# A change to a kernel

A Trainium2 kernel in raw Bass. Each change is traced through the code before it is run; then its result is given, and at the end why.

## The inputs

From the reference program:

~~~python
D_MODEL = 1024
BATCH = 1
SEQ = 256
DEPTH = 2
CTX_LEN = 256
GRID_W = 64
N_MIXERS = 4
Q_BLOCK = 128
ROPE_THETA = 10000.0
NORM_EPS = 1e-6
N_MOD = 9
D_FF = 2816
NEG_INF = -1e30
DA_QK_DIM = 64
DA_HEADS = D_MODEL // (2 * DA_QK_DIM)
DA_V_DIM = 2 * DA_QK_DIM
DA_QKV = 2 * DA_HEADS * 2 * DA_QK_DIM + DA_HEADS * DA_V_DIM
GA_HEAD_DIM = 128
GA_HEADS = D_MODEL // GA_HEAD_DIM
GA_KV_HEADS = 2
MLA_HEADS = 16
MLA_Q_RANK = 256
MLA_KV_RANK = 128
MLA_NOPE_DIM = 64
MLA_ROPE_DIM = 32
MLA_V_DIM = 64
SWA_HEAD_DIM = 64
SWA_HEADS = D_MODEL // SWA_HEAD_DIM
SWA_KV_HEADS = 2
WINDOW = 128
BAND = Q_BLOCK + 2 * WINDOW
ROPE_THETA_2 = 500000.0
ROPE_DIM = 16
DSA_HEADS = 8
DSA_HEAD_DIM = 64
DSA_NOPE_DIM = DSA_HEAD_DIM - ROPE_DIM
DSA_KV_RANK = 128
DSA_V_DIM = 64
IDX_HEADS = 4
IDX_DIM = 64
INDEX_TOPK = 256
SB_HEADS = 8
SB_HEAD_DIM = 64
ML_HEADS = 4
ML_HEAD_DIM = 128
ML_CHUNK = 64
ML_CONV = 4
N_BRANCHES = 3
BRANCH_WIDTH = 512
DSA_Q_WIDTH = DSA_HEADS * DSA_HEAD_DIM
def setup_inputs(seed=0):
    out = dict(first_inputs(seed))
    for name, value in second_inputs(seed + 1).items():
        if name != "x":
            out[name + "_2"] = value
    return out
def setup_inputs(seed=0):
    import zlib
    import numpy as np
    out = dict(_drawn_inputs(seed))
    spreads = {}
    factors = {'da_subln': 4.095,
     'ga_q_norm': 8.0,
     'ga_k_norm': 8.0,
     'dsa_kv_norm_w_2': 8.0,
     'ml_i_bias_2': 182.065,
     'ml_f_bias_2': 3.047,
     'ml_norm_w_2': 8.0,
     'norm_w_2': 4.714,
     'final_norm_w_2': 22.691}
    for name, (base, spread) in spreads.items():
        noise = np.random.default_rng([zlib.crc32(name.encode()), seed]).standard_normal(out[name].shape)
        drawn = base * np.exp(spread * noise) if base else spread * noise
        out[name] = __import__('jax').numpy.asarray(drawn.astype(out[name].dtype))
    for name, factor in factors.items():
        out[name] = (out[name] * factor).astype(out[name].dtype)
    return out
~~~

## The kernel

This version passes the check below. Parts that the changes do not touch are left out, as marked.

~~~python
from contextlib import ExitStack
import math
import numpy as np
import concourse.bass as bass
from concourse import mybir
F32 = mybir.dt.float32
F32R = mybir.dt.float32r
ACT = mybir.ActivationFunctionType
ALU = mybir.AluOpType
AX = mybir.AxisListType
P = 128
D = 1024
KC = D // P
S = 256
TT = 2 * S
# ... lines 16 to 71 left out
HALF_SLOT = [n for n, k in enumerate(KINDS) if k == "w" for _ in range(2)]
# ... lines 73 to 99 left out
def program(nc, wk, x_in, cols_in, crow_in, tabs_in, htabs_in, trig_in, uk_in, uv_in, out):
    with ExitStack() as ctx:
        def sem(name):
            return ctx.enter_context(nc.semaphore(name))
# ... lines 104 to 114 left out
        hT = place("fixed", "hT", KC * TT)
# ... lines 116 to 136 left out
        yT = place("mixer", "yT", KC * TT)
        sq = place("mixer", "sq", KC * TT)
# ... lines 139 to 168 left out
        at["sq2"] = at["rows"]
        sq2 = place("sq2", "sq2", KC * S)
# ... lines 171 to 196 left out
        acc_step = sem("acc_step")
        crow_ready = sem("crow_ready")
        condb_ready = sem("condb_ready")
        x_ready = sem("x_ready")
        pmod_done = sem("pmod_done")
        const_ready = sem("const_ready")
        htabs_ready = sem("htabs_ready")
        trig_ready = sem("trig_ready")
        uw_ready = sem("uw_ready")
        a_free = sem("a_free")
        v_free = sem("v_free")
        v_done = sem("v_done")
        cond_ready = sem("cond_ready")
        mod_ready = sem("mod_ready")
        gate_ready = sem("gate_ready")
        sq_ready = sem("sq_ready")
        ss_done = sem("ss_done")
        rstd_ready = sem("rstd_ready")
        t_ready = sem("t_ready")
        u_ready = sem("u_ready")
        ulo_ready = sem("ulo_ready")
        hhi_ready = sem("hhi_ready")
        hlo_ready = sem("hlo_ready")
        y_done = sem("y_done")
# ... lines 221 to 226 stand in the diff
        hr_ready = sem("hr_ready")
        hn_ready = sem("hn_ready")
        s_full = sem("s_full")
        max_ready = sem("max_ready")
        e_ready = sem("e_ready")
        p_ready = sem("p_ready")
        pt_full = sem("pt_full")
        pt_ready = sem("pt_ready")
        o_done = sem("o_done")
        o_free = sem("o_free")
        ohi_ready = sem("ohi_ready")
        olo_ready = sem("olo_ready")
        lam_sum = sem("lam_sum")
        lam_ready = sem("lam_ready")
        act_step = sem("act_step")
        dve_step = sem("dve_step")
        b2 = {k: sem("b2_" + k) for k in (
            "ckvt_done", "ckvt_ready", "gates_ready", "gateT_done", "gcol_ready", "iwT_ready", "iwT_done",
            "o_pair", "br_ready", "brhi_ready", "brlo_ready", "z_full", "soft", "gate_soft",
            "sp", "cum", "lga", "a_ready", "ms_full", "mdist", "mw", "msw", "mo_done", "mo_free", "mx", "mln_var",
            "mln_rstd", "mh_ready", "mt_done", "conv", "qk_silu", "qabs", "idx_done", "mixed", "mixhi", "mixlo")}
        out_done = sem("out_done")
        def tab(name, a=0, b=None):
            n = TAB_AT[name]
            if name in TABS:
                return tabs[:, n + a:n + (TABS[name] if b is None else b)]
            return htabs[:, n + a:n + (HTABS[name] if b is None else b)]
# ... lines 254 to 275 left out
        block = ctx.enter_context(nc.Block())
        @block.sync
        def _(sp):
            sp.dma_start(cols[:, 0:NCOLS], cols_in).then_inc(const_ready, 16)
            sp.dma_start(condb[:, :], crow_in).then_inc(crow_ready, 16)
            n = 0
            def load(count):
                nonlocal n
                for _ in range(count):
                    if n >= NRING:
                        before = n - NRING
                        if KINDS[before] == "w":
                            sp.wait_ge(wlo_ready, 2 * NTH_OF_KIND[before])
                        elif KINDS[before] == "p":
                            sp.wait_ge(pmod_done, NTH_OF_KIND[before])
                        else:
                            sp.wait_ge(acc_ready, NTH_OF_KIND[before])
                    sp.dma_start(ringed(n, 0, SLOT), wk[n * P:(n + 1) * P, :]).then_inc(w_ready[n % NRING], 16)
                    n += 1
            load(2)
            sp.dma_start(tabs[:, :], tabs_in).then_inc(const_ready, 16)
            load(2)
            sp.dma_start(hT[:, :], x_in).then_inc(x_ready, 16)
            load(len(FIRST) - 4 + NRING)
            sp.dma_start(trig[:, :], trig_in[0]).then_inc(trig_ready, 16)
            load(FT + FT // 2 + ADA_BY[0] - FIRST_A + 16)
            sp.wait_ge(rope_ready, 16)
            sp.dma_start(trig[:, :], trig_in[1]).then_inc(trig_ready, 16)
            load(2 * (FT + FT // 2) + ADA_BY[2] - ADA_BY[0] + 10)
            sp.wait_ge(acc_ready, len(ADA_JOBS))
            sp.dma_start(htabs[:, :], htabs_in).then_inc(htabs_ready, 16)
            sp.wait_ge(rope_ready, 26)
            sp.dma_start(trig[:, :], trig_in[2]).then_inc(trig_ready, 16)
            load(FT + FT // 2 - 4 + 8)
            for lay in range(DEPTH):
# ... lines 311 to 317 stand in the diff
            assert n == NSLOTS
            sp.wait_ge(t_ready, T_READY_END)
            sp.dma_start(out, uT[:, 0:KC * S]).then_inc(out_done, 16)
            sp.wait_ge(out_done, 16)
        @block.tensor
        def _(pe):
            mm = nc.tensor.matmul
            H = a = v = parts = norms = 0
            sq_seen = ulo_seen = y_seen = h_seen = 0
            rots = hss = units = ofree = hids = 0
            o_seen = 0
            def three(bank, hi, lo, x_hi, x_lo, first, last):
                mm(bank, hi, x_hi, start=first, stop=False)
                mm(bank, hi, x_lo, start=False, stop=False)
                return mm(bank, lo, x_hi, start=False, stop=last)
            def weights(h):
                pe.wait_ge(wlo_ready, h + 1)
            def bank_a():
                nonlocal a
                if a >= 2:
                    pe.wait_ge(a_free, a - 1)
                a += 1
                return bankA[(a - 1) % 2]
            def bank_v():
                nonlocal v
                if v >= 2:
                    pe.wait_ge(v_free, v - 1)
                v += 1
                return bankV[(v - 1) % 2]
            def column(bank, T, xh, xl, stride, ready=None, seen=0, per=1):
                nonlocal H
                for k in range(KC):
                    if ready is not None:
                        pe.wait_ge(ready, seen - (KC - 1 - k) * per)
# ... lines 352 to 356 left out
            def two_columns(banks, T, xh, xl, stride, ready, seen, per=1):
                nonlocal H
                weights(H + 1)
                for k in range(KC):
                    pe.wait_ge(ready, seen - (KC - 1 - k) * per)
# ... lines 362 to 368 left out
            def shifts(s):
                pe.wait_ge(w_ready[PE_SLOT[s] % NRING], 16 * (PE_SLOT[s] // NRING + 1))
                for t in range(2):
                    to = 2 * (2 * s + t)
                    for k in range(KC):
                        at_k = (2 * k + t) * P
                        last = mm(bankM[:, to:to + 2], ringed(PE_SLOT[s], at_k, at_k + P), cond[:, 2 * k:2 * k + 2],
                                  start=k == 0, stop=k == KC - 1)
                last.then_inc(pmod_done, 1)
            def norm_term(c, T, ready, seen, src=sq, stride=TT):
# ... lines 379 to 381 left out
                pe.wait_ge(ready, seen + c + 1)
# ... lines 383 to 387 left out
            def norm_sum(T, ready, seen, src=sq, stride=TT):
                for c in range(KC):
                    norm_term(c, T, ready, seen, src, stride)
# ... lines 391 to 397 left out
            def ffn_out(T):
# ... lines 399 to 404 left out
                for j in range(FT - NW):
                    weights(H + j)
                    pe.wait_ge(hlo_ready, hids + j + 1)
                    for m in range(KC):
                        if j == 0:
# ... lines 410 to 413 left out
                            elif OUT_BANK[m] in (2, 3):
                                pe.wait_ge(v_free, v - 3 + OUT_BANK[m])
# ... lines 416 to 515 left out
            for sub in range(6):
# ... lines 517 to 560 left out
                else:
# ... lines 562 to 564 left out
                    for t in range(10):
# ... lines 566 to 570 left out
                        mm(ps[6 + t % 2][:, 0:w], tab("ones"), sq[:, n:n + w],
# ... lines 572 to 593 left out
            for lay in range(DEPTH):
                norm_sum(S, sq_ready, sq_seen, src=sq2, stride=S)
# ... lines 596 to 658 left out
                for h in range(DSA_HEADS):
                    pe.wait_ge(o_free, ofree - DSA_HEADS + h + 1)
                    if h == 0:
                        pe.wait_ge(v_free, v)
# ... lines 663 to 674 left out
                def sb_first(h):
                    n = 8 * lay + h
                    if n >= 2:
                        pe.wait_ge(b2["sp"], n - 1)
# ... lines 679 to 682 left out
                def sb_second(h):
# ... lines 684 to 687 left out
                    pe.wait_ge(b2["sp"], n + 1)
# ... lines 689 to 762 left out
            norm_sum(S, sq_ready, sq_seen, src=sq2, stride=S)
            assert H == HALVES
        @block.scalar
        def _(act):
            f = nc.scalar.activation
            H = K = a = v = parts = 0
            steps = norms = 0
            t_seen = h_seen = hid = mid = units = ofree = o_n = 0
            eps = col("eps")
            def step(ins):
                nonlocal steps
                ins.then_inc(act_step, 1)
                steps += 1
                act.wait_ge(act_step, steps)
            def rms_inverse(dst, src, count):
                step(f(dst, src, ACT.Ln, bias=eps, scale=1.0 / count))
                return f(dst, dst, ACT.Exp, scale=-0.5)
            def high():
                nonlocal K
                if K < HALVES:
                    n = HALF_SLOT[K]
                    act.wait_ge(w_ready[n % NRING], 16 * (n // NRING + 1))
                    f(half_hi(K, 0, HALF), ringed(n, K % 2 * HALF, (K % 2 + 1) * HALF), ACT.Copy).then_inc(whi_ready, 1)
                    K += 1
            def used():
                nonlocal H
# ... lines 789 to 798 stand in the diff
                nc.scalar.preload_act_table_set("natural_log_exp_and_others")
            def norm(T):
                nonlocal norms
                norms += 1
                act.wait_ge(ss_done, norms)
                rms_inverse(rstd[:, 0:T], bankN[:, 0:T], D).then_inc(rstd_ready, 1)
            def modulate(sub, T):
                nonlocal t_seen
                for c in range(KC):
                    for s in range(T // S):
                        t_seen += 1
                        act.wait_ge(t_ready, t_seen)
                        piece = slice(c * TT + s * S, c * TT + (s + 1) * S)
                        f(u_hi[:, piece], uT[:, piece], ACT.Identity,
                          bias=modt[:, sub * 48 + 2 * c + s:sub * 48 + 2 * c + s + 1]).then_inc(u_ready, 1)
            def ffn(T, nth):
                nonlocal a, v, hid
                nc.scalar.preload_act_table_set("silu_and_others")
                def hidden_high(j):
                    nonlocal hid
                    act.wait_ge(v_free, v + j + 1)
                    b = hid % NH * TT
                    f(h_hi[:, b:b + T], hidden[:, j * T:(j + 1) * T], ACT.Copy).then_inc(hhi_ready, 1)
                    hid += 1
                for j in range(FT):
# ... lines 824 to 836 left out
                for m in range(KC):
                    act.wait_ge(y_copied, nth * KC + m + 1)
                    f(sq[:, m * TT:m * TT + T], yT[:, m * TT:m * TT + T], ACT.Square).then_inc(ysq_ready, 1)
# ... lines 840 to 857 left out
            def y_tiles(T):
                def one(m, bank):
                    f(yT[:, m * TT:m * TT + T], bank[:, 0:T], ACT.Copy)
                    return f(sq[:, m * TT:m * TT + T], bank[:, 0:T], ACT.Square)
# ... lines 862 to 877 left out
                    if u >= 2:
                        act.wait_ge(o_done, units + u - 1)
                    src, dst = specs[u](u % 2, None)
                    f(dst, src, ACT.Copy).then_inc(pt_ready, 1)
                def output(u):
                    nonlocal ofree
                    if (u + 1) % (N // 8):
                        return
                    act.wait_ge(o_done, units + u + 1)
                    ofree += 1
                    heads_out(u // (N // 8), ps[7 if ofree % 2 else 4]).then_inc(o_free, 1)
                for u in range(N + 2):
                    if u < N:
                        exponentials(u)
                    if 1 <= u <= N:
                        turned(u - 1)
                    if u >= 2:
                        output(u - 2)
                units += N
            nc.scalar.preload_act_table_set("silu_and_others")
            act.wait_ge(crow_ready, 16)
            f(condb[:, :], condb[:, :], ACT.Silu).then_inc(condb_ready, 1)
            act.wait_ge(const_ready, 32)
            f(cond[:, :], col("cond", 0, 2 * KC), ACT.Silu).then_inc(cond_ready, 1)
# ... lines 902 to 908 stand in the diff
                    f(small[:, SM_LAM:SM_LAM + 2], ps[7][:, 0:2], ACT.Exp).then_inc(act_step, 1)
                    steps += 1
                norm(T)
                if sub == 0:
                    for _ in range(NW):
                        high()
                modulate(sub, T)
                if sub in FFN_SUBS:
                    ffn(T, FFN_SUBS.index(sub))
                elif sub == 1:
                    tiles(16, lambda m, bank: f(qk[:, m * TT:(m + 1) * TT], bank[:, :], ACT.Copy))
                    for s in range(4):
                        value_tiles(4, lambda t, bank, s=s: f(
                            mix[:, DA_V_AT + t * D + s * 256:DA_V_AT + t * D + (s + 1) * 256], bank[:, 0:256], ACT.Copy))
                    v += 16
                    specs = []
                    for h, qt, klo in DA_UNITS:
                        def spec(b, i, w=TT - klo):
                            if i is None:
                                return ps[5 + b][:, 0:w], mix[:, DA_PT + b * 512:DA_PT + b * 512 + w]
                            n = DA_PROB + b * 1024 + i * 512
                            return ps[2 * b + i][:, 0:w], mix[:, n:n + w]
                        specs.append(spec)
                    def head_out(h, bank):
# ... lines 933 to 948 left out
                else:
                    def qk_tile(t, bank, first=0):
# ... lines 951 to 954 left out
                        return f(sq[:, n:n + w], bank[:, 0:w], ACT.Square)
                    tiles(8, qk_tile)
                    tiles(2, lambda t, bank: qk_tile(t, bank, 8))
                    value_tiles(4, lambda t, bank: f(
                        mix[:, GA_V_AT + t * 256:GA_V_AT + (t + 1) * 256], bank[:, 0:256], ACT.Copy))
                    v += 10
                    for t in range(10):
                        w = S if t < 8 else TT
                        act.wait_ge(hs_done, DA_HEADS + t + 1)
                        if t >= 2:
                            act.wait_ge(hn_ready, DA_HEADS + t - 1)
                        b = (t % 2) * TT
                        rms_inverse(hr[:, b:b + w], ps[6 + t % 2][:, 0:w], GA_HD).then_inc(hr_ready, 1)
                    specs = []
                    for h, qt, klo in GA_UNITS:
                        def spec(b, i):
                            if i is None:
                                return ps[5 + b][:, :], mix[:, GA_PT + b * 512:GA_PT + (b + 1) * 512]
                            return ps[2 * b][:, :], mix[:, GA_PROB + b * 512:GA_PROB + (b + 1) * 512]
                        specs.append(spec)
                    def head_out(h, bank):
                        f(u_hi[:, h * TT:h * TT + S], bank[:, 0:S], ACT.Copy)
                        return f(uT[:, h * TT:h * TT + S], bank[:, 0:S], ACT.Copy)
                    softmax_units(specs, 1, GA_HD ** -0.5, head_out)
                    y_tiles(S)
                norm(T)
                if sub in FFN_SUBS:
# ... lines 982 to 993 stand in the diff
                    act.wait_ge(t_ready, t_seen)
                    f(tile(uh2, c), tile(t2, c), ACT.Copy).then_inc(u_ready, 1)
                def ckv_krope(t, bank):
                    if t:
                        return f(kr[:, :], bank[:, 0:S], ACT.Copy)
                    f(ckv[:, :], bank[:, 0:S], ACT.Copy)
                    return f(tile(zt, 0), bank[:, 0:S], ACT.Square)
                tiles(2, ckv_krope)
                tiles(1, lambda t, bank: f(ik[:, :], bank[:, 0:S], ACT.Copy))
                used()
                def operand(t, bank):
                    if t < 2:
                        return f(tile(iq, t), bank[:, 0:S], ACT.Copy)
                    if t < 6:
                        return f(tile(dq, t - 2), bank[:, 0:S], ACT.Copy, scale=DSA_HD ** -0.5)
                    if t < 10:
                        return f(tile(sbq, t - 6), bank[:, 0:S], ACT.Copy, scale=SB_HD ** -0.5)
                    if t < 14:
                        return f(tile(sbk, t - 10), bank[:, 0:S], ACT.Copy)
                    return f(padded(t - 14, 4, S), bank[:, 0:S], ACT.Copy)
                tiles(22, operand)
                act.wait_ge(v_free, v + 1)
                step(f(rows(0), rows(6), ACT.Abs))
                step(f(rows(0), rows(0), ACT.Exp, scale=-1.0))
# ... lines 1018 to 1045 left out
                for h in range(DSA_HEADS):
                    for qt in range(2):
                        def spec(b, i, nk=P * (qt + 1)):
                            if i is None:
# ... lines 1050 to 1056 left out
                for h in range(SB_HEADS + 1):
                    n = 8 * lay + h
                    if h < SB_HEADS:
                        act.wait_ge(b2["z_full"], n + 1)
                        if h >= 2:
                            act.wait_ge(b2["sp"], n - 1)
# ... lines 1063 to 1066 left out
                        act.wait_ge(b2["lga"], n)
                        f(sx((h - 1) % 2, 2), sx((h - 1) % 2, 2), ACT.Exp).then_inc(b2["a_ready"], 1)
                    if 1 <= h <= 4:
                        branch_high(h - 1)
                act.wait_ge(b2["gcol_ready"], lay + 1)
                f(small[:, SM_LN + 40:SM_LN + 48], small[:, SM_GCOL + 8:SM_GCOL + 16], ACT.Exp,
                  scale=-1.0).then_inc(b2["mx"], 1)
                for h in range(ML_HEADS):
                    act.wait_ge(b2["mdist"], 4 * lay + h + 1)
                    f(sx(h % 2, 2), sx(h % 2, 0), ACT.Exp, scale=-1.0).then_inc(b2["mw"], 1)
                    branch_high(4 + h)
                act.wait_ge(b2["mln_var"], lay + 1)
                rms_inverse(small[:, SM_LN + 24:SM_LN + 32], small[:, SM_LN + 16:SM_LN + 24],
                            ML_HD).then_inc(b2["mln_rstd"], 1)
                for h in range(ML_HEADS):
                    branch_high(8 + h)
                for g in range(BRANCHES):
                    for half in range(4):
                        used()
                        if g == BRANCHES - 1:
                            for m in (2 * half, 2 * half + 1):
                                act.wait_ge(b2["mixed"], KC * lay + m + 1)
                                f(tile(uh2, m), tile(mixed, m), ACT.Copy).then_inc(b2["mixhi"], 1)
                v += 24
                parts += 12
# ... lines 1092 to 1098 stand in the diff
        def _(dve):
            ts, tt, stt = nc.vector.tensor_scalar, nc.vector.tensor_tensor, nc.vector.scalar_tensor_tensor
            H = K = a = v = parts = 0
            steps = norms = 0
            t_n = u_n = rots = hns = units = hids = 0
            adas = ada_halves = o_n = 0
            def mark(ins):
                nonlocal steps
                ins.then_inc(dve_step, 1)
                steps += 1
            def step(ins):
                mark(ins)
                dve.wait_ge(dve_step, steps)
            def scale(sub):
                lay, k = sub // 3, sub % 3
                g = (lay * 6 + 2 * k) * 16
                stt(modA[:, sub * 16:(sub + 1) * 16], modt[:, sub * 48 + 16:sub * 48 + 32], 1.0,
                    col("norm_g", g, 16), ALU.add, ALU.mult).then_inc(mod_ready, 1)
            def gate(sub):
                lay, k = sub // 3, sub % 3
                g = (lay * 6 + 2 * k + 1) * 16
                stt(modC[:, sub * 16:(sub + 1) * 16], modt[:, sub * 48 + 32:sub * 48 + 48], 1.0 if k == 1 else 0.5,
                    col("norm_g", g, 16), ALU.mult, ALU.mult).then_inc(gate_ready, 1)
            def ada_half():
                nonlocal adas, ada_halves
                sub, tile0 = ADA_JOBS[adas]
                slot, t = ADA_SLOT[adas], ada_halves % 2
                dve.wait_ge(w_ready[slot % NRING], 16 * (slot // NRING + 1))
                to = sub * 48 + 2 * (tile0 + t)
                bias = (sub // 3 * 72 + sub % 3 * 24 + tile0 + t) * 2
                for c in range(2):
                    if t == 1:
                        dve.wait_ge(acc_step, 3 * adas + 1 + c)
                    elif adas and c == 0:
                        dve.wait_ge(acc_step, 3 * adas)
                    elif adas:
                        dve.wait_ge(acc_ready, adas)
                    last = nc.vector.tensor_tensor_reduce(
                        waste[:, c * D:(c + 1) * D], ringed(slot, t * D, (t + 1) * D), condb[:, c * D:(c + 1) * D],
                        1.0, col("ada_b", bias + c), ALU.mult, ALU.add, modt[:, to + c:to + c + 1])
                    last.then_inc(acc_ready if (t, c) == (1, 1) else acc_step, 1)
                ada_halves += 1
                adas += t
            def low():
                nonlocal K
                if K < HALVES:
                    dve.wait_ge(whi_ready, K + 1)
                    tt(half_lo(K, 0, HALF), ringed(HALF_SLOT[K], K % 2 * HALF, (K % 2 + 1) * HALF),
                       half_hi(K, 0, HALF).bitcast(F32), ALU.subtract).then_inc(wlo_ready, 1)
                    K += 1
            def pre(sub, T):
                nonlocal norms, t_n, u_n
# ... lines 1151 to 1156 stand in the diff
                    piece = slice(c * TT + s * S, c * TT + (s + 1) * S)
                    shift = modt[:, sub * 48 + 2 * c + s:sub * 48 + 2 * c + s + 1]
                    stt(u_lo[:, piece], uT[:, piece], shift, u_hi[:, piece].bitcast(F32),
                        ALU.add, ALU.subtract).then_inc(ulo_ready, 1)
                behind = 3
                pieces = KC * (T // S)
                for j in range(pieces):
                    c, s = divmod(j, T // S)
                    if j >= behind:
                        low_part(j - behind)
                    n = c * TT + s * S
                    k = sub * 16 + 2 * c + s
                    stt(uT[:, n:n + S], hT[:, n:n + S], modA[:, k:k + 1], rstd[:, s * S:(s + 1) * S],
                        ALU.mult, ALU.mult).then_inc(t_ready, 1)
                    t_n += 1
                    if sub == 0 and j in (4, 7, 10):
                        low()
                for j in range(pieces - behind, pieces):
                    low_part(j)
                u_n += pieces
            def post(sub, T):
                nonlocal norms, t_n
                norms += 1
                dve.wait_ge(rstd_ready, norms)
                dve.wait_ge(gate_ready, sub + 1)
                pieces = [(c, s) for c in range(KC) for s in range(T // S)]
                behind = 2
                for j in range(len(pieces) + behind):
                    if j < len(pieces):
                        c, s = pieces[j]
                        n = c * TT + s * S
                        k = sub * 16 + 2 * c + s
                        stt(yT[:, n:n + S], yT[:, n:n + S], modC[:, k:k + 1], rstd[:, s * S:(s + 1) * S],
                            ALU.mult, ALU.mult).then_inc(t_ready, 1)
                    if j >= behind:
                        c, s = pieces[j - behind]
                        n = c * TT + s * S
# ... lines 1194 to 1201 stand in the diff
                def hidden_low(j):
                    nonlocal hids
                    b = hids % NH * TT
                    dve.wait_ge(hhi_ready, hids + 1)
                    tt(h_lo[:, b:b + T], hidden[:, j * T:(j + 1) * T], h_hi[:, b:b + T].bitcast(F32),
                       ALU.subtract).then_inc(hlo_ready, 1)
                    hids += 1
                for j in range(FT):
                    for _ in range(ADA_IN[nth][j]):
                        ada_half()
                    low()
                    if j == FT - 1:
                        for i in range(NH):
                            hidden_low(i)
                    dve.wait_ge(a_free, a + 1)
                    dve.wait_ge(half_done, H + 2)
                    h = hidden[:, j * T:(j + 1) * T]
                    tt(h, bankV[v % 2][:, 0:T], h, ALU.mult).then_inc(v_free, 1)
                    a, v, H = a + 1, v + 1, H + 2
                    for _ in range(ADA_IN[nth][j]):
                        ada_half()
                    low()
                for j in range(FT - NW):
                    if j % 2:
                        for _ in range(2 * ADA_OUT[nth][j // 2]):
# ... lines 1227 to 1238 left out
                for m in range(KC):
# ... lines 1240 to 1243 left out
                    nc.vector.tensor_copy(yT[:, m * TT:m * TT + T], ps[OUT_BANK[m]][:, 0:T]).then_inc(y_copied, 1)
                dve.wait_ge(y_copied, (nth + 1) * KC)
                low()
            def lows(n):
                nonlocal H, a
                for _ in range(n):
                    low()
                H += n
            def rope(x, cos, sin, scratch):
# ... lines 1253 to 1255 left out
                tt(scratch, bankV[v % 2][:, 0:S], sin, ALU.mult).then_inc(v_free, 1)
                v += 1
                step(tt(x, x, cos, ALU.mult))
                dve.wait_ge(v_free, v)
                tt(x, x, scratch, ALU.add).then_inc(rope_ready, 1)
            def head_norm(x, gain, r):
# ... lines 1262 to 1264 left out
                stt(x, x, gain, r, ALU.mult, ALU.mult).then_inc(hn_ready, 1)
            def softmax_units(specs, ni, scale, mix_lambda=False):
                nonlocal units
                N = len(specs)
                def maxima(u):
# ... lines 1270 to 1273 left out
                    if specs[u][1] is None:
# ... lines 1275 to 1277 left out
                    else:
# ... lines 1279 to 1281 left out
                        mark(nc.vector.tensor_tensor_reduce(dst, src, mask, 1.0, NEG, ALU.add, ALU.max, small[:, k:k + 1]))
                        peak = small[:, k:k + 1]
                    dve.wait_ge(dve_step, steps)
                    ts(small[:, k + 2:k + 2 + ni], peak, -scale, None, ALU.mult).then_inc(max_ready, 1)
                def probabilities(u):
# ... lines 1287 to 1290 left out
                    if mix_lambda:
                        mark(ts(p[0], p[0], small[:, k + 6:k + 7], None, ALU.mult))
                        step(ts(small[:, k + 7:k + 8], small[:, k + 7:k + 8], small[:, SM_NLAM:SM_NLAM + 1], None, ALU.mult))
                        stt(p[0], p[1], small[:, k + 7:k + 8], p[0], ALU.mult, ALU.add).then_inc(p_ready, 1)
                    else:
                        ts(p[0], p[0], small[:, k + 6:k + 7], None, ALU.mult).then_inc(p_ready, 1)
# ... lines 1297 to 1303 left out
            tt(small[:, 0:2], col("lam", 0, 2), col("lam", 2, 2), ALU.mult).then_inc(dve_step, 1)
# ... lines 1305 to 1312 left out
            mark(ts(small[:, SM_SUBG:SM_SUBG + 1], col("subln"), 1.0 - LAMBDA_INIT, None, ALU.mult))
            stt(small[:, SM_NLAM:SM_NLAM + 1], small[:, SM_LAM + 1:SM_LAM + 2], LAMBDA_INIT,
                small[:, SM_LAM:SM_LAM + 1], ALU.subtract, ALU.subtract).then_inc(lam_ready, 1)
            dve.wait_ge(pmod_done, FIRST_P)
            mark(tt(modt[:, 0:4 * FIRST_P], bankM[:, 0:4 * FIRST_P], col("ada_b", 0, 4 * FIRST_P), ALU.add))
            dve.wait_ge(dve_step, steps)
            dve.wait_ge(x_ready, 16)
            for sub in range(6):
# ... lines 1321 to 1324 left out
                elif sub == 1:
# ... lines 1326 to 1344 left out
                    def head_low(h):
# ... lines 1346 to 1349 left out
                        tt(u_lo[:, b], uT[:, b], u_hi[:, b].bitcast(F32), ALU.subtract).then_inc(olo_ready, 1)
# ... lines 1351 to 1358 left out
                else:
# ... lines 1360 to 1371 left out
                    specs = [(lambda b, i: ps[2 * b][:, :], None,
                              lambda b: [mix[:, GA_PROB + b * 512:GA_PROB + (b + 1) * 512]]) for _ in GA_UNITS]
                    softmax_units(specs, 1, GA_HD ** -0.5)
                    for h in range(GA_HEADS):
                        dve.wait_ge(o_free, DA_HEADS + h + 1)
                        b = slice(h * TT, h * TT + S)
                        tt(u_lo[:, b], uT[:, b], u_hi[:, b].bitcast(F32), ALU.subtract).then_inc(olo_ready, 1)
# ... lines 1379 to 1381 left out
                if sub in FFN_SUBS:
                    for _ in range(NW - 1):
                        low()
            for lay in range(DEPTH):
# ... lines 1386 to 1393 left out
                for c in range(KC + behind):
                    if c < KC:
                        stt(tile(t2, c), tile(hT, c), col("norm2", lay * KC + c),
                            rstd[:, 0:S], ALU.mult, ALU.mult).then_inc(t_ready, 1)
                        t_n += 1
                    if c >= behind:
                        u_n += 1
                        dve.wait_ge(u_ready, u_n)
                        tt(tile(ul2, c - behind), tile(t2, c - behind), tile(uh2, c - behind).bitcast(F32),
# ... lines 1403 to 1411 left out
                mark(ts(rows(1), gate_rows("ml_i"), gate_bias("ml_i"), None, ALU.add))
                ts(rows(6), gate_rows("ml_f"), gate_bias("ml_f"), None, ALU.add).then_inc(v_free, 1)
# ... lines 1414 to 1425 left out
                step(stt(rows(6), rows(6), 0.0, rows(0), ALU.min, ALU.subtract))
                step(nc.vector.tensor_tensor_scan(rows(5), rows(7),
                                                  rows(6), 0.0, ALU.mult, ALU.add))
                step(tt(rows(2), rows(1), rows(5), ALU.subtract))
                step(nc.vector.tensor_tensor_scan(rows(3), rows(2),
                                                  rows(2), 0.0, ALU.max, ALU.max))
                tt(rows(4), rows(5), rows(3),
                   ALU.add).then_inc(b2["gates_ready"], 1)
                dve.wait_ge(b2["iwT_done"], lay + 1)
                step(nc.vector.tensor_copy(iwn[:, :], ps[6][:, 16:24]))
                for qt in range(2):
                    w = P * (qt + 1)
                    sc = score[:, qt * S:qt * S + w]
                    for h in range(IDX_HEADS):
                        dve.wait_ge(b2["idx_done"], 8 * lay + 4 * qt + h + 1)
                        dst = sc if h == 0 else tile(tmp, h % 2, 0, w)
                        ts(dst, bankV[v % 2][:, 0:w], 0.0, iwn[:, qt * 4 + h:qt * 4 + h + 1], ALU.max,
                           ALU.mult).then_inc(v_free, 1)
                        v += 1
                        dve.wait_ge(v_free, v)
                        if h:
                            step(tt(sc, sc, dst, ALU.add))
                        lows(1)
                    diag = score[:, qt * S + qt * P:qt * S + w]
                    step(tt(diag, diag, tab("causalfar"), ALU.add))
                dve.wait_ge(b2["gateT_done"], lay + 1)
                nc.vector.tensor_copy(small[:, SM_GCOL:SM_GCOL + 16], ps[6][:, 0:16]).then_inc(b2["gcol_ready"], 1)
                for k in range(8):
# ... lines 1454 to 1456 left out
                    step(ts(tile(conv, k), padded(k, 1, S), taps[0], None, ALU.mult))
                    for j in range(1, ML_TAPS):
                        last = stt(tile(conv, k), padded(k, 1 + j, S), taps[j], tile(conv, k), ALU.mult, ALU.add)
# ... lines 1460 to 1464 left out
                for qt in range(2):
# ... lines 1466 to 1472 left out
                    step(ts(mb, sc, (OUT_OF_REACH + TAKEN) / 2, NEG, ALU.is_gt, ALU.mult))
                    diag = maskb[:, qt * S + qt * P:qt * S + w]
                    step(tt(diag, diag, tab("causalneg"), ALU.add))
# ... lines 1476 to 1484 left out
                for j in range(4):
                    dve.wait_ge(b2["o_pair"], 12 * lay + j + 1)
                    tt(tile(zt, j), bankV[j % 2][:, 0:S], tile(zt, j), ALU.mult).then_inc(b2["br_ready"], 1)
                def branch_low(j):
                    dve.wait_ge(b2["brhi_ready"], 12 * lay + j + 1)
                    tt(tile(br_lo, j), tile(zt, j), tile(br_hi, j).bitcast(F32), ALU.subtract)\
                        .then_inc(b2["brlo_ready"], 1)
                def sb_softplus(h):
# ... lines 1493 to 1496 left out
                    step(stt(sx(h % 2, 0), ps[h % 2][:, 0:384], 0.0, sx(h % 2, 1), ALU.max, ALU.add))
                    tt(sx(h % 2, 0), sx(h % 2, 0), tab("strict01"), ALU.mult).then_inc(b2["sp"], 1)
                def sb_log(h):
# ... lines 1500 to 1503 left out
                    stt(sx(h % 2, 2), ps[2 + h % 2][:, 0:384], 0.0, tab("strictneg"), ALU.min,
                        ALU.add).then_inc(b2["lga"], 1)
                def sb_gate(j):
                    dve.wait_ge(b2["o_pair"], 12 * lay + 4 + 2 * j + 2)
                    tt(tile(zt, 4 + j), ps[4 + 3 * (j % 2)][:, 0:S], tile(zt, 4 + j),
                       ALU.mult).then_inc(b2["br_ready"], 1)
# ... lines 1510 to 1526 left out
                def ml_weigh(h):
# ... lines 1528 to 1531 left out
                    step(tt(sx(h % 2, 2), sx(h % 2, 2), tab("incl01"), ALU.mult))
                    stt(sx(h % 2, 1), ps[h % 2][:, 0:384], ML_HD ** -0.5, sx(h % 2, 2), ALU.mult,
                        ALU.mult).then_inc(b2["msw"], 1)
                def ml_divide(h):
# ... lines 1536 to 1540 left out
                    for t in range(2):
                        den, floor = o[:, 256 * t + 128:256 * t + 129], SM_LN + 40 + 4 * t + h
                        step(stt(small[:, k + t:k + t + 1], den, -1.0, small[:, floor:floor + 1], ALU.mult, ALU.max))
                        step(tt(small[:, k + t:k + t + 1], den, small[:, k + t:k + t + 1], ALU.max))
                    step(nc.vector.reciprocal(small[:, k + 2:k + 4], small[:, k:k + 2]))
                    for t in range(2):
                        g = 4 * t + h
                        last = ts(sbq[:, g * P:(g + 1) * P], o[:, 256 * t:256 * t + 128], small[:, k + 2 + t:k + 3 + t],
                                  None, ALU.mult)
# ... lines 1550 to 1563 left out
                step(nc.vector.tensor_reduce(small[:, L:L + 8], hb, AX.X, ALU.add))
                step(ts(small[:, L + 8:L + 16], small[:, L:L + 8], 1.0 / P, None, ALU.mult))
# ... lines 1566 to 1569 left out
                step(tt(sbk[:, :], sbq[:, :], sbq[:, :], ALU.mult))
                nc.vector.tensor_reduce(small[:, L + 16:L + 24], wb, AX.X, ALU.add).then_inc(b2["mln_var"], 1)
                for j in range(4):
                    mark(tt(tile(zt, 8 + j), tile(zt, 8 + j), tile(zt, 12 + j), ALU.mult))
                dve.wait_ge(b2["mln_rstd"], lay + 1)
                for g in range(8):
                    last = ts(sbq[:, g * P:(g + 1) * P], sbq[:, g * P:(g + 1) * P], small[:, L + 24 + g:L + 25 + g], None,
                              ALU.mult)
# ... lines 1578 to 1582 left out
                for h in range(ML_HEADS):
                    stt(tile(zt, 8 + h), ps[5 + h // 2][:, (h % 2) * S:(h % 2 + 1) * S],
                        col("mln", lay * 4 + h), tile(zt, 8 + h), ALU.mult, ALU.mult)\
# ... lines 1586 to 1588 left out
                def mixed_low(m):
                    dve.wait_ge(b2["mixhi"], KC * lay + m + 1)
                    tt(tile(ul2, m), tile(mixed, m), tile(uh2, m).bitcast(F32), ALU.subtract)\
                        .then_inc(b2["mixlo"], 1)
                for g in range(BRANCHES):
                    for m in range(KC):
# ... lines 1595 to 1601 left out
                        to = tile(mixed, m)
                        if g:
                            part = tile(tmp, m % 2)
                            tt(part, bankV[v % 2][:, 0:S], gate, ALU.mult).then_inc(v_free, 1)
                            v += 1
                            dve.wait_ge(v_free, v)
                            last = tt(to, to, part, ALU.add)
                            if g == BRANCHES - 1:
                                last.then_inc(b2["mixed"], 1)
                            else:
                                mark(last)
                        else:
                            tt(to, bankV[v % 2][:, 0:S], gate, ALU.mult).then_inc(v_free, 1)
                            v += 1
                        if m % 2:
                            low()
                        if g == BRANCHES - 1 and m >= 2:
                            mixed_low(m - 2)
                    dve.wait_ge(dve_step, steps)
                    dve.wait_ge(v_free, v)
                mixed_low(KC - 2)
                mixed_low(KC - 1)
                for m in range(KC):
                    H += 1
                    dve.wait_ge(half_done, H)
                    tt(tile(hT, m), bankV[v % 2][:, 0:S], tile(hT, m), ALU.add).then_inc(v_free, 1)
                    v += 1
                    low()
            norms += 1
            dve.wait_ge(rstd_ready, norms)
            dve.wait_ge(v_free, v)
            for c in range(KC):
                stt(uT[:, c * S:(c + 1) * S], tile(hT, c), col("final", c), rstd[:, 0:S],
                    ALU.mult, ALU.mult).then_inc(t_ready, 1)
# ... lines 1636 to 1641 stand in the diff
        self.n = 0
    def slot(self, *tiles):
        at = 0
        for w, c0, c1 in tiles:
            k, width = w.shape[0] // P, c1 - c0
            to = self.a[self.n, :, at:at + k * width].reshape(P, k, width)
            to[...] = w[:, c0:c1].reshape(k, P, width).transpose(1, 0, 2)
            at += k * width
        self.n += 1
    def rows(self, w):
        self.a[self.n].reshape(P, 2, D)[...] = w.T.reshape(2, P, D).transpose(1, 0, 2)
        self.n += 1
    def tiles(self, w, c0, c1):
        for c in range(c0, c1, 2 * P):
            self.slot((w, c, c + P), (w, c + P, c + 2 * P))
    def values(self, w, c0, c1):
        for c in range(c0, c1, 2 * P):
            self.slot((w, c, c + 2 * P))
def pack_weights(z):
    wk = Stream()
    pending = []
    def ada(sub, part=range(12)):
        lay, k = sub // 3, sub % 3
        return [(z["ada_w"][lay], (12 * k + s) * 2 * P) for s in part]
    def mod_slot():
        w, c = pending.pop(0)
        wk.rows(w[:, c:c + 2 * P])
    def ffn(f, mods):
# ... lines 1670 to 1672 left out
        for j in range(FT):
            wk.slot((w_in, j * P, (j + 1) * P), (w_in, D_FF + j * P, D_FF + (j + 1) * P))
            for _ in range(ADA_IN[f][j]):
                mod_slot()
        for k in range(0, FT, 2):
            wk.slot((w_out[k * P:(k + 1) * P], 0, D), (w_out[(k + 1) * P:(k + 2) * P], 0, D))
            for _ in range(ADA_OUT[f][k // 2]):
# ... lines 1680 to 1701 left out
    for lay in range(DEPTH):
# ... lines 1703 to 1710 left out
        for k, to in GATE_ROWS.items():
            odd[:, 3 * P + to:3 * P + to + 4] = part(k)
# ... lines 1713 to 1804 left out
~~~

## The check

Each version is built for the chip and then run in the instruction-level simulator with its race detector on. The run must end, and the outputs must be finite and agree with the reference within bounds. A version can fail by a data race, a semaphore race, a deadlock, NaN or inf, wrong values, a read of memory that it has not written, or a refusal by the build. The simulator fills memory that was never written with NaN and refuses most reads of bytes that still belong to an earlier tile.

## Change 1, to the kernel above

~~~diff
--- before.py
+++ after.py
@@ -221,6 +221,7 @@
         ysq_ready = sem("ysq_ready")
         y_copied = sem("y_copied")
         h_ready = sem("h_ready")
+        hctx_ready = sem("hctx_ready")
         rot_done = sem("rot_done")
         rope_ready = sem("rope_ready")
         hs_done = sem("hs_done")
@@ -311,7 +312,7 @@
                 if lay:
                     sp.wait_ge(b2["o_pair"], 12 * lay - 8)
                 else:
-                    sp.wait_ge(h_ready, 5 * 2 * KC + KC)
+                    sp.wait_ge(h_ready, 6 * KC)
                 sp.dma_start(wuk[:, :], uk_in[lay]).then_inc(uw_ready, 16)
                 sp.dma_start(wuv[:, :], uv_in[lay]).then_inc(uw_ready, 16)
                 load(47 if lay == 0 else 39)
@@ -789,10 +790,12 @@
                 H += 1
                 act.wait_ge(half_done, H)
                 high()
-            def squares(T, ready, seen, step_of, to=sq, src_stride=TT):
+            def squares(T, ready, seen, to=sq, src_stride=TT):
                 for c in range(KC):
                     if ready is not None:
-                        act.wait_ge(ready, seen + (c + 1) * step_of)
+                        act.wait_ge(ready, seen + c + 1)
+                    if ready is h_ready and T == TT:
+                        act.wait_ge(hctx_ready, seen + c + 1)
                     f(to[:, c * src_stride:c * src_stride + T], hT[:, c * src_stride:c * src_stride + T],
                       ACT.Square).then_inc(sq_ready, 1)
             def exp_ln_tables():
@@ -902,7 +905,7 @@
             act.wait_ge(x_ready, 16)
             for sub in range(6):
                 T = S if sub == 5 else TT
-                squares(T, h_ready if sub else None, h_seen - KC * (TT // S), TT // S)
+                squares(T, h_ready if sub else None, h_seen - KC)
                 if sub == 0:
                     exp_ln_tables()
                     act.wait_ge(lam_sum, 1)
@@ -982,12 +985,12 @@
                     for _ in range(NW - 1):
                         used()
                 t_seen += KC * (T // S)
-                h_seen += KC * (T // S)
+                h_seen += KC
             for lay in range(DEPTH):
                 if lay:
-                    squares(S, v_free, v - KC, 1, sq2, S)
+                    squares(S, v_free, v - KC, sq2, S)
                 else:
-                    squares(S, h_ready, h_seen - KC, 1, sq2, S)
+                    squares(S, h_ready, h_seen - KC, sq2, S)
                 norm(S)
                 for c in range(KC):
                     t_seen += 1
@@ -1092,7 +1095,7 @@
                 for m in range(KC):
                     used()
                 v += KC
-            squares(S, v_free, v - KC, 1, sq2, S)
+            squares(S, v_free, v - KC, sq2, S)
             norm(S)
             assert H == K == HALVES
         @block.vector
@@ -1151,6 +1154,8 @@
                 norms += 1
                 dve.wait_ge(mod_ready, sub + 1)
                 dve.wait_ge(rstd_ready, norms)
+                if sub:
+                    dve.wait_ge(hctx_ready, KC * sub)
                 def low_part(j):
                     c, s = divmod(j, T // S)
                     dve.wait_ge(u_ready, u_n + j + 1)
@@ -1194,8 +1199,10 @@
                         to = c * S if sub == 5 else n
                         dve.wait_ge(t_ready, t_n + j - behind + 1)
                         if sub == 5:
-                            dve.wait_ge(h_ready, 5 * 2 * KC + (c // 2 + 1 if c else 0))
-                        tt(hT[:, to:to + S], hT[:, n:n + S], yT[:, n:n + S], ALU.add).then_inc(h_ready, 1)
+                            dve.wait_ge(h_ready, 5 * KC + (c // 2 + 1 if c else 0))
+                        if s == 0:
+                            stt(hT[:, to:to + S], yT[:, n:n + S], 1.0, hT[:, n:n + S], ALU.mult,
+                                ALU.add).then_inc(h_ready, 1)
                 t_n += len(pieces)
             def ffn(T, nth):
                 nonlocal H, a, v, hids
@@ -1636,6 +1643,17 @@
                 t_n += 1
             assert t_n == T_READY_END
             assert H == K == HALVES
+        @block.gpsimd
+        def _(pool):
+            seen = 0
+            for sub in range(5):
+                seen += 2 * KC
+                for c in range(KC):
+                    n = c * TT + S
+                    pool.wait_ge(t_ready, seen + 2 * c + 2)
+                    nc.gpsimd.tensor_tensor(hT[:, n:n + S], hT[:, n:n + S], yT[:, n:n + S],
+                                            ALU.add).then_inc(hctx_ready, 1)
+                seen += 2 * KC
 class Stream:
     def __init__(self):
         self.a = np.empty((NSLOTS, P, SLOT), np.float32)
~~~

### Trace

1. The diff, hunk by hunk.
- (a) adds semaphore `hctx_ready`.
- (b) changes SP's wait before `wuk`/`wuv` from `5 * 2 * KC + KC` = 88 to `6 * KC` = 48.
- (c) `squares` loses `step_of`, waits `seen + c + 1`, and adds a `hctx_ready` wait when `ready is h_ready and T == TT`.
- (d), (e), (f) adjust its callers and make `h_seen += KC`.
- (g) `pre` waits `hctx_ready >= KC * sub` when sub > 0.
- (h) `post` does only the s == 0 half of hT, as `stt`, with the sub 5 wait based on `5 * KC`.
- (i) a GpSimd block adds yT into the s == 1 half of hT for subs 0 to 4.

2. Count of `h_ready`. Subs 0 to 4 run with T = TT, so `pieces` holds 16 entries, 8 with s == 0. Each sub gives 8 increments, so sub 4 ends at 40. Sub 5 has T = S, 8 entries, all s == 0, ending at 48. SP's 48 is therefore reachable and is the last one. The old 88 was 80 + 8, which confirms that sub 4's post really runs with TT.

3. ACT's counts. At sub 1 `h_seen` = 8, seen = 0, and waits run 1..8. At sub 3, seen = 16 and waits run 17..24. At sub 5, seen = 32 and waits run 33..40. In layer 0 of the second part `h_seen` = 48, so waits run 41..48. The positional calls `squares(S, v_free, v - KC, sq2, S)` now bind `to=sq2, src_stride=S`, matching the new signature. With T = S no `hctx_ready` wait is made, and only the S columns are read.

4. The GpSimd wait values. DVE increments `t_ready` in `pre` 16 times, then in `post` 16 times per sub. Pool's `seen` is 16 for sub 0. Piece (c, 1) is number 2c+1 counted from 0, so its completion brings the count to seen + 2c + 2: 18 for c = 0, 32 for c = 7. For sub 2, `seen` = 80, so c = 3 waits 88. For sub 4, `seen` = 144 and the last wait is 160, which is 5 * 32. ACT's `t_seen`, with 16 in `modulate` and 16 at the loop end, tells the same totals. Every wait is exact, since VectorE is a strict FIFO and only it is seen to increment `t_ready`.

5. Could Pool and DVE wait for each other? `pre(1)` waits for `hctx_ready >= 8`, and those eight adds need `t_ready` up to 32, all issued in `post(0)` before it. `pre(5)` waits 40; Pool gives 5 * 8 = 40, needing 160. In `post`, DVE never waits for Pool. ACT's `squares` for sub 1 needs `hctx_ready` 1..8, also after `post(0)` only. No cycle among the printed waits.

6. Is Pool's input ready? yT[c, s=1] is scaled in place by the `stt(yT...)` whose increment Pool awaits. hT's context half was last written by the x DMA (sub 0) or by Pool's earlier add. DVE passed `dve.wait_ge(x_ready, 16)` before any `t_ready`, so the DMA is ordered through DVE. The earlier add is ordered by `pre`'s hctx wait. The Trainium skill's GPSIMD page warns that consecutive Pool instructions do not order the cores; here each core rereads its own 16 partitions, and the DVE chain supplies a completion wait as well.

7. Who may still be reading the context half when Pool overwrites it? ACT's `squares` of that sub precede `rstd_ready` of `pre`. `pre`'s `stt(uT, hT, modA...)` increments `t_ready`, counted before the post pieces. `low_part` reads uT, not hT. So the write comes after both readers.

8. Who reads the new hT context half next? ACT's square of tile c reads 512 columns after `h_ready` seen+c+1 (S half) and `hctx_ready` seen+c+1 (context half). Pool's increment c+1 belongs to tile c because Pool walks c in order. DVE's `pre` reads all after `KC * sub`; its own S half is ordered by `rstd_ready`, which ACT gives after the squares that waited for `h_ready`. Sub 1 gives 8, sub 4 gives 32; both match.

9. Is yT overwritten while Pool still reads it? In FFN subs DVE writes yT with `tensor_copy` after its own `pre` wait. In sub 1 ACT writes through `y_tiles` after its `squares` waited for hctx 8; in sub 4, `y_tiles(S)` follows hctx 32, and `post(4)` scales the context half after `pre(4)` waited 32. Sub 5 differs because ACT skips the hctx wait. Before `modulate`, ACT writes only sq, rstd and possibly `half_hi`. `modulate` waits on `t_ready` from `pre(5)`, which stands behind hctx 40. sq and yT are separate places, so nothing there touches Pool's bytes.

10. Sub 5 compaction writes `to = c * S`. For c = 1 the target is columns 256..511, the context half of tile 0, which Pool wrote in sub 4; for c = 7 it is 1792..2047, the context half of tile 3. Pool's last add is ordered by hctx 40 in `pre(5)`. For even c the target is tile c/2's S half: c = 2 waits 42, when piece 1 (the 42nd increment) is done; c = 6 waits 44, when piece 3 is done. c = 0 is in place. The index base change is right.

11. SP's earlier wait. Does 48 still cover Pool? The 48th increment comes from DVE beyond `pre(5)`, so all Pool adds are complete before `wuk` and `wuv` land, whatever they overlay.

12. Operand legality. `tensor_tensor` on GpSimd takes two SBUF inputs of [128, 256] and an SBUF output; no PSUM operand appears. All start at partition 0, and the in-place add names identical bytes. The `stt` computes yT * 1.0 + hT, the same fp32 sum. DVE and GpSimd contend for the shared port pair, which the SBUF page of the Trainium skill describes as blocking for one instruction, a cost in time. One semaphore more fits the 256 on the core, of which some are reserved, by the printed names, although the ring size is unseen.

13. Unseen waits. PE declares an `h_seen`, which no printed line of its block uses, and lines 1386 to 1393 on DVE are omitted. No printed line outside the diff waits on `h_ready` with the old count, so no finding follows.

14. Weighing. No fault was found. The riskiest new access is Pool's read-modify-write of hT's context half against ACT's squares and DVE's compaction. It is closed by `act.wait_ge(hctx_ready, seen + c + 1)` and by `dve.wait_ge(hctx_ready, KC * sub)`, which reaches 40 before sub 5. The remaining doubt is an omitted `h_ready` wait. The forecast is that the version passes.

Verdict before the run: it passes the check (chance of passing: 90 in 100).

### Result

The version passed the check. It also gave the right result on a Trainium2 chip.

## Why change 1 passed

A near version failed with a data race:

~~~text
RaceCondition: Single-core race (core 0)
WRITE(hidden_72) without proper synchronization with prior op READ(yT_69) which is Pool instruction #40, but this WRITE is only synchronized with Pool instructions through #37.
Prior Instruction I-24781 :  PL TensorTensor wait:S[t_ready]>=150 out=[dt.float32@hT_52_set+1280:[[4096, 128], [1, 256]]] in=[dt.float32@hT_52_set+1280:[[4096, 128], [1, 256]], dt.float32@yT_69_set+1280:[[4096, 128], [1, 256]]] op=AluOpType.add  update:S[hctx_ready]++1
[cut]
~~~

From that version to this one:

~~~diff
--- before.py
+++ after.py
@@ -1155,5 +1155,5 @@
                 dve.wait_ge(mod_ready, sub + 1)
                 dve.wait_ge(rstd_ready, norms)
-                if 0 < sub < 5:
+                if sub:
                     dve.wait_ge(hctx_ready, KC * sub)
                 def low_part(j):
~~~

The weakest place is the start of sub 5. There T = S, so ACT's `if ready is h_ready and T == TT` skips its wait on `hctx_ready`, while Pool's eight adds of sub 4 may still be reading the context half of yT. `if sub: dve.wait_ge(hctx_ready, KC * sub)` makes DVE wait for 5 * 8 = 40, all of Pool's increments, before it issues any `t_ready` of `pre(5)`. ACT's `modulate` waits for those, so what follows is behind Pool too.

The near version skipped this wait only at sub 5. Its message names a Pool add waiting for `t_ready` >= 150. That is 144 + 2 * 2 + 2, so sub 4, c = 2, offset 1280 = 2 * 512 + 256. The write is to hidden_72, which therefore shares bytes with yT_69. The add is the 35th by count and #40 in the message; at the same offset #37 is the 32nd, which likely reflects the last wait left, `KC * 4` = 32. The writer is likely ACT in `ffn`; its line is left out.

The deciding rule, from the message and the code: a buffer placed over another must be ordered after every engine that still reads the old one.

The trace in hindsight. The forecast was right. Step 9 decided it: `modulate` waits on `t_ready` "from `pre(5)`, which stands behind hctx 40". That is the chain the near version cut. The step never named `hidden` as the next owner of yT's bytes; its placement and writer are in left-out lines, and step 14 ranked the hT accesses as riskiest instead. The recounts hold: `h_ready` ends at 48, the `t_ready` waits run from 18 to 160, and the compaction of c = 2 and c = 6 waits for 42 and 44. Step 13 left the omitted PE and DVE waits open; the pass settles them for the simulator, and the correct result on the chip is reported separately.

To carry over. When part of an in-place update moves to another engine, check that its last round is awaited before its input buffer's bytes are reused under another name, especially where a special last trip skips one of the waits.
